# A change to a kernel

A Trainium2 kernel in raw Bass. Each change is traced through the code before it is run; then its result is given, and at the end why.

## The inputs

From the reference program:

~~~python
D_MODEL = 1024
BATCH = 1
SEQ = 512
DEPTH = 1
SSM_HEADDIM = 64
SSM_HEADS = 16
SSM_INNER = SSM_HEADS * SSM_HEADDIM
SSM_GROUPS = 2
SSM_HPG = SSM_HEADS // SSM_GROUPS
SSM_STATE = 64
CONV_K = 4
CHUNK = 128
CONV_DIM = SSM_INNER + 2 * SSM_GROUPS * SSM_STATE
ATT_HEADS = 8
ATT_HEADDIM = 128
ATT_INNER = ATT_HEADS * ATT_HEADDIM
Q_BLOCK = 128
N_BRANCHES = 2
EPS = 1e-6
IN_SPLITS = (SSM_INNER, CONV_DIM, SSM_HEADS, ATT_INNER, ATT_INNER, ATT_INNER, ATT_INNER, ATT_HEADS, N_BRANCHES * D_MODEL)
IN_COLS = int(sum(IN_SPLITS))
DEPTH_2 = 2
N_A = DEPTH_2 // 2
N_B = DEPTH_2 - N_A
N_HEADS = 16
HEAD_DIM = D_MODEL // N_HEADS
CONV_W = 31
FFN_DIM = 2816
FFN_CONV_W = 3
PLE_DIM = 256
LN_EPS = 1e-5
DN_ALPHA = (2.0 * DEPTH_2) ** 0.25
DN_BETA = (8.0 * DEPTH_2) ** -0.25
_drawn_inputs = setup_inputs
def setup_inputs(seed=0):
    out = dict(first_inputs(seed))
    for name, value in second_inputs(seed + 1).items():
        if name != "x":
            out[name + "_2"] = value
    return out
def setup_inputs(seed=0):
    import zlib
    import numpy as np
    out = dict(_drawn_inputs(seed))
    spreads = {}
    factors = {'b_ada': 8.0,
     'norm_w': 4.372,
     'conv_b': 25.32,
     'd_skip': 200.0,
     'ssm_norm_w': 6.897,
     'b_gate': 29.973,
     'a_pw1_b_2': 8.0,
     'a_dw_b_2': 6.556,
     'a_ln_g_2': 75.281,
     'a_ln_b_2': 70.806,
     'a_pw2_b_2': 24.338,
     'ffn_conv_b_2': 8.0}
    for name, (base, spread) in spreads.items():
        noise = np.random.default_rng([zlib.crc32(name.encode()), seed]).standard_normal(out[name].shape)
        drawn = base * np.exp(spread * noise) if base else spread * noise
        out[name] = __import__('jax').numpy.asarray(drawn.astype(out[name].dtype))
    for name, factor in factors.items():
        out[name] = (out[name] * factor).astype(out[name].dtype)
    return out
~~~

## The kernel

This version passes the check below. Parts that the changes do not touch are left out, as marked.

~~~python
from contextlib import ExitStack
import numpy as np
import concourse.bass as bass
from concourse import mybir
F32 = mybir.dt.float32
F32R = mybir.dt.float32r
BF16 = mybir.dt.bfloat16
ACT = mybir.ActivationFunctionType
ALU = mybir.AluOpType
AX_X = mybir.AxisListType.X
P = 128
D = 1024
T = 512
# ... lines 14 to 48 left out
STAGES = [("xbc", XBC_C // 2), ("q", 4), ("z", 4), ("k", 4), ("ssm_out", 8), ("v", 4), ("za", 4), ("att_out", 8),
          ("w_out", 4), ("pw1", 8), ("pw2", 4), ("gate0", 4), ("up0", FC), ("down0", 4 * DOWN_S),
# ... lines 51 to 77 left out
class Chain:
    def __init__(self, eng, sem):
        self.eng, self.sem, self.base, self.k = eng, sem, 0, 0
    def did(self, ins):
        ins.then_inc(self.sem, 1)
        self.k += 1
    def settle(self, but=0):
        self.eng.wait_ge(self.sem, self.base + self.k - but)
# ... lines 86 to 104 left out
def build(nc, w, w_ada, w_small, w_ple, p_t, x_t, par, out):
    with ExitStack() as ctx:
# ... lines 107 to 110 left out
        def sem(name):
            return ctx.enter_context(nc.semaphore(name))
# ... lines 113 to 122 left out
        HT = T // 2
        ACC = at("ACC", 188, [P, 2, 2, HT])
        S01 = at("S01", 188, [P, T])
        SQ = at("SQ", 192, [P, 2, T])
        VAR = at("VAR", 196, [P, 2, HT])
# ... lines 128 to 193 left out
        GX = small("GX", [P, KC])
        CSIL = small("CSIL", [P, KC])
        COLS = small("COLS", [P, 7])
        MEANC, ONEC, NEGC, EPS_LN, EPS_RMS, SGN, PAIRC = (COLS[:, i:i + 1] for i in range(7))
# ... lines 198 to 208 left out
        PS = ctx.enter_context(nc.psum_tensor("PS", [P, 8, T], F32))
# ... lines 210 to 221 left out
        act_own, dve_own, pool_own = sem("act_own"), sem("dve_own"), sem("pool_own")
# ... lines 223 to 232 left out
        xc_ready = sem("xc_ready")
        dt_ps, dt_u, dt_e, dt_w, dt_l, dt_x, dt_d, dt_rows = (sem(s) for s in (
            "dt_ps", "dt_u", "dt_e", "dt_w", "dt_l", "dt_x", "dt_d", "dt_rows"))
        tok_ps, tok_ready, bt_ps, bt_ready, cb_ps, cb_ready = (sem(s) for s in (
            "tok_ps", "tok_ready", "bt_ps", "bt_ready", "cb_ps", "cb_ready"))
        xt_ps, xt_used, e_ps, e_exp, ce_ready, st_ps, st_ready = (sem(s) for s in (
            "xt_ps", "xt_used", "e_ps", "e_exp", "ce_ready", "st_ps", "st_ready"))
        seg_ps, seg_ready, seg_exp, mt_ready, y_ps, y_used = (sem(s) for s in (
            "seg_ps", "seg_ready", "seg_exp", "mt_ready", "y_ps", "y_used"))
        zs_ready, yz_ready = sem("zs_ready"), sem("yz_ready")
        sig_ready = sem("sig_ready")
        lg_ready, nm_ready, p_exp, pn_ready, tr_ready, pt_ready, pv_done, ot_ready = (sem(s) for s in (
            "lg_ready", "nm_ready", "p_exp", "pn_ready", "tr_ready", "pt_ready", "pv_done", "ot_ready"))
        za_ready, ya_ready, ya_hi, ya_lo = (sem(s) for s in ("za_ready", "ya_ready", "ya_hi", "ya_lo"))
        mg_ready, mg_hi, mg_lo = sem("mg_ready"), sem("mg_hi"), sem("mg_lo")
        hc_hi, hc_lo, dw_hi, dw_lo, dg_ready, cp_ps, cv_ready, cv_sum = (sem(s) for s in (
            "hc_hi", "hc_lo", "dw_hi", "dw_lo", "dg_ready", "cp_ps", "cv_ready", "cv_sum"))
        sele_ready = sem("sele_ready")
        cs_ready, csx_hi, csx_lo = sem("cs_ready"), sem("csx_hi"), sem("csx_lo")
        ple_in, ple_hi, ple_lo, pg_ready, pg_used = (sem(s) for s in (
            "ple_in", "ple_hi", "ple_lo", "pg_ready", "pg_used"))
        gc_ready, sl_ready, ff_hi, ff_lo = (sem(s) for s in ("gc_ready", "sl_ready", "ff_hi", "ff_lo"))
        tri_ready = sem("tri_ready")
        sz_ps, sz_exp, sp_ready, sp_hi, sp_lo = (sem(s) for s in (
            "sz_ps", "sz_exp", "sp_ready", "sp_hi", "sp_lo"))
        tri_done, a_ready, sb_pv = (sem(s) for s in ("tri_done", "a_ready", "sb_pv"))
        so_hi, so_lo = sem("so_hi"), sem("so_lo")
        qk_hi = sem("qk_hi")
        s01_ready, m0_ps, d_ready, lsq_ready, lsq_used = (sem(s) for s in (
            "s01_ready", "m0_ps", "d_ready", "lsq_ready", "lsq_used"))
        half_done, st_acc, lst_ps, shift_sq, var_ready, lstd_ready = (sem(s) for s in (
            "half_done", "st_acc", "lst_ps", "shift_sq", "var_ready", "lstd_ready"))
        lt_ready, lhi_ready, ln_ready = sem("lt_ready"), sem("lhi_ready"), sem("ln_ready")
        out_ready, out_done = sem("out_ready"), sem("out_done")
        ADA_PARTS = (1, 0, 2)
        N_X, N_SSM, N_CONV = range(3)
        LN_OF = {N_CONV: 0}
        LN_AFTER = {"w_out": 0, "pw2": 1, "down0": 2, "wo": 3, "down1": 4}
        SHIFT_OF = {"pw2": 0, "down0": 1, "wo": 2, "down1": 3}
        D0 = {"w_out": 0, "pw2": 2, "down0": 5, "wo": 8, "down1": 11}
        NP = KC // 2
        KH = 4
        def cols(h):
            return slice(h * HT, (h + 1) * HT)
        def pair(t, p, cc=slice(0, T)):
            return t[:, 2 * p:2 * p + 2, cc]
        def per_group(stage):
            return DOWN_S if stage.startswith("down") else 1
        def last_bank(stage):
            return 2 * ((GROUP0[stage] + COUNT[stage] // per_group(stage) - (per_group(stage) == 1)) % 2)
        SIG0, _n = {}, 0
        for s in ("ssm_out", "att_out", "pw1", "gate0", "gate1"):
            SIG0[s] = _n
            _n += COUNT[s]
        K_PART = [range(0), range(0, 4), range(4, 8), range(0)]
        GATE_LAG = 3
        FIRST_LO = True
        def pe_taps(s):
            return PE_LAST if isinstance(s.val(), int) and s.val() == KC - 1 else PE_TAPS
        def ple_bank(layer, j):
            return 2 * ((GROUP0[f"gate{layer}"] + 1) % 2) if j % 2 else 6
        SB_OFF = {0: 0, 1: T, 3: T + 3 * P, 2: 2 * T}
        SB_PARTS = (slice(T, SBC), slice(0, T))
        block = ctx.enter_context(nc.Block())
        @block.gpsimd
        def _(pool):
# ... lines 299 to 306 left out
            for c, v in ((MEANC, 1.0 / D), (ONEC, 1.0), (NEGC, -1.0), (EPS_LN, LN_EPS), (EPS_RMS, RMS_EPS),
# ... lines 308 to 310 left out
            own.settle()
            own.did(nc.gpsimd.memset(SGN[32:64], -1.0))
            own.settle()
# ... lines 314 to 322 left out
            def ln_lo(stage):
                i = LN_AFTER[stage]
                for h in range(2):
                    for p in range(NP):
                        pool.wait_ge(lhi_ready, 2 * NP * i + NP * h + p + 1)
                        nc.gpsimd.tensor_tensor(pair(L, p, cols(h)), pair(X, p, cols(h)),
                                                pair(H, p, cols(h)).bitcast(F32), ALU.subtract).then_inc(ln_ready, 1)
            ln_lo("w_out")
            for m in range(KC):
                g = SLOT0["pw1"] + m + 1
                if m or not FIRST_LO:
                    pool.wait_ge(w_hi, g + 1)
                    pool.wait_ge(w_lo, g)
                    nc.gpsimd.tensor_tensor(WL[:, g % 2], RAW[:, g % 2], WH[:, g % 2].bitcast(F32),
                                            ALU.subtract).then_inc(w_lo, 1)
# ... lines 338 to 345 left out
                nc.gpsimd.tensor_tensor(HCL[:, m % 2, :], HC[:, m, :], HCH[:, m % 2, :].bitcast(F32),
                                        ALU.subtract).then_inc(hc_lo, 1)
# ... lines 348 to 374 left out
        def _(pe):
# ... lines 376 to 437 left out
            def norm(n):
                for m in range(KC):
                    pe.wait_ge(sq_ready, KC * n + m + 1)
                    nc.tensor.matmul(NB, MEANC.to_broadcast([P, P]), TT[:, m % 2, :], start=m == 0,
                                     stop=m == KC - 1).then_inc(sq_used, 1)
            def mean(n):
                pe.wait_ge(sum_ready, LN_OF[n] + 1)
                nc.tensor.matmul(MB, MEANC.to_broadcast([P, P]), TT[:, 2, :], start=True,
                                 stop=True).then_inc(mean_ready, 1)
            def ln_shift(stage):
                pe.wait_ge(s01_ready, SHIFT_OF[stage] + 1)
                nc.tensor.matmul(PS[:, 6, :], PAIRC.to_broadcast([P, P]), S01[:], start=True,
                                 stop=True).then_inc(m0_ps, 1)
            def ln_stats(stage, h):
                pe.wait_ge(st_acc, 2 * LN_AFTER[stage] + h + 1)
                if stage not in SHIFT_OF:
                    nc.tensor.matmul(PS[:, 4 + h, HT:T], MEANC.to_broadcast([P, P]), ACC[:, h, 1, :],
                                     start=True, stop=True).then_inc(lst_ps, 1)
                    return
                nc.tensor.matmul(PS[:, 4 + h, :], MEANC.to_broadcast([P, P]), ACC[:, h].rearrange("p a t -> p (a t)"),
# ... lines 458 to 492 left out
            def mixed(stage, units, ready):
                for j in range(COUNT[stage] - 1):
                    slot(Step(j), stage, units, ready if j == 0 else None,
                         midway=(lambda: ln_shift(stage)) if j == 1 and stage in SHIFT_OF else None)
# ... lines 497 to 560 left out
            def seg(h):
# ... lines 562 to 566 left out
                nc.tensor.matmul(ps, SEL[:, h:h + 1].to_broadcast([P, P]), CSX[:], start=True, stop=False)
                nc.tensor.matmul(ps, IDB[:], M_SSM[:].unsqueeze(1).to_broadcast([P, NT, P]), start=False,
# ... lines 569 to 601 left out
            def logits(i):
# ... lines 603 to 612 left out
                nc.tensor.matmul(ps[:, 0:n], SEL[:, 32 + h:33 + h].to_broadcast([P, P]), CSX[:, 0:n], start=False,
# ... lines 614 to 640 left out
            mixed("w_out", ((MH, ML), (MH, ML)), (mg_lo, lambda k: k + 1))
# ... lines 642 to 652 left out
            first_slot("pw1", "w_out", (hl, hl), True)
# ... lines 654 to 721 left out
            def tri(h):
# ... lines 723 to 725 left out
                for ex, ready in ((EXH[h % 2], sp_hi), (EXL[h % 2], sp_lo)):
                    pe.wait_ge(ready, 2 * h + 1)
                    for kc in (1, 2, 3, 0):
                        if kc == 0:
                            pe.wait_ge(ready, 2 * h + 2)
                        for jc in range(kc, NT):
                            o = SB_OFF[kc] + (jc - kc) * P
                            w = T - jc * P
                            lhs = TRIR[:, 0:P] if kc == jc else TRIR[:, P:P + 1].to_broadcast([P, P])
# ... lines 735 to 758 left out
        def _(act):
            own = Chain(act, act_own)
            a = nc.scalar.activation
            tables = nc.scalar.preload_act_table_set
# ... lines 763 to 779 left out
            def squares(n, src, ready=None):
                tables("sqrt_and_others")
# ... lines 782 to 788 left out
                a(TT[:, 2, :], NB, ACT.Sqrt, bias=EPS_LN if n in LN_OF else EPS_RMS).then_inc(std_ready, 1)
            def norm_hi(n, dst, hi, bias=None, func=ACT.Identity, ms=range(KC)):
                for m in ms:
                    act.wait_ge(t_ready, KC * n + m + 1)
                    if bias is None:
                        a(hi[:, m, :], dst[:, m, :], ACT.Copy).then_inc(hi_ready, 1)
                    else:
                        a(hi[:, m, :], dst[:, m, :], func, bias=bias(m))
                        a(dst[:, m, :], dst[:, m, :], func, bias=bias(m)).then_inc(hi_ready, 1)
# ... lines 798 to 801 left out
            a(AEXP[0:SSM_HEADS], PAR[0:SSM_HEADS, PCOL["a_log"]:PCOL["a_log"] + 1], ACT.Exp).then_inc(c_ready, 1)
# ... lines 803 to 809 left out
            for m in range(KC):
                act.wait_ge(t_ready, m + 1)
                a(H[:, m, :], XN[:, m, :], ACT.Identity, bias=ADAV[:, m:m + 1], scale=GX[:, m:m + 1])
                a(XN[:, m, :], XN[:, m, :], ACT.Identity, bias=ADAV[:, m:m + 1],
                  scale=GX[:, m:m + 1]).then_inc(hi_ready, 1)
# ... lines 815 to 820 left out
            tables("silu_and_others")
            slots("xbc", xbc, head=2, tail=1)
            act.wait_ge(dt_u, 2)
            a(SM[0:SMALL, 1, :], SM[0:SMALL, 1, :], ACT.Exp).then_inc(dt_e, 1)
            act.wait_ge(dt_w, 1)
            a(SM[0:SMALL, 3, :], SM[0:SMALL, 2, :], ACT.Ln).then_inc(dt_l, 1)
# ... lines 827 to 831 left out
            a(SM[0:SSM_HEADS, 1, :], SM[0:SSM_HEADS, 1, :], ACT.Exp).then_inc(dt_d, 1)
# ... lines 833 to 835 left out
            for r in range(HPG):
                act.wait_ge(e_ps, r + 1)
                a(EL[:, r, :], PS[:, 6 + r % 2, P - 1::P], ACT.Exp)
                a(CE[:, r, :], PS[:, 6 + r % 2, :], ACT.Exp).then_inc(e_exp, 1)
            def copy(stage, dst, m0, scale):
                def body(s, p):
                    evacuated(s, stage)
                    act.wait_ge(bank_free, s.val(1, GROUP0[stage]))
                    a(rows(dst, s.val(2, m0), 2), PS[:, 2 * p:2 * p + 2, :], ACT.Copy,
                      scale=scale).then_inc(bank_free, 1)
# ... lines 846 to 851 left out
            for h in range(SSM_HEADS):
# ... lines 853 to 857 left out
                a(MT[:, h % 2, :], MT[:, h % 2, :], ACT.Exp).then_inc(seg_exp, 1)
# ... lines 859 to 862 left out
            tables("silu_and_others")
# ... lines 864 to 866 left out
            def gates(stage, bias0, name):
                def body(s, p):
                    evacuated(s, stage)
                    a(TT[:, p, :], PS[:, 2 * p + 1, :], ACT.Sigmoid,
                      bias=dcol(name, s.val(1, bias0))).then_inc(sig_ready, 1)
# ... lines 872 to 894 left out
            tables("sigmoid_and_others")
            slots("ssm_out", gates("ssm_out", 0, "b_gate"))
            slots("v", v_copy("v", VTOK_F, 0), head=COUNT["v"])
            tables("exp_and_others")
# ... lines 899 to 922 left out
            for i in range(n + 2):
# ... lines 924 to 928 left out
                if i < n:
# ... lines 930 to 933 left out
                    a(TT[:, i % 4, 0:w_], PS[:, 4 + i % 2, 0:w_], ACT.Exp, bias=STAT[:, 0, i:i + 1],
                      accum_out=STAT[:, 1, i:i + 1]).then_inc(p_exp, 1)
                if i >= 2:
                    p_turned(i - 2)
                if i % NT == 1 and i // NT >= GATE_LAG and i < n:
                    gated_hi(i // NT - GATE_LAG)
            gated_hi(FOX_HEADS - GATE_LAG)
            za(COUNT["za"] - 1)
            for m in range(FOX_HEADS - GATE_LAG + 1, FOX_HEADS):
                gated_hi(m)
            tables("sigmoid_and_others")
            def att_out(s, p):
                gates("att_out", KC, "b_gate")(s, p)
                act.wait_ge(mg_ready, s.val(1, 1))
                a(rows(MH, s.val(), 1), rows(P1, s.val(), 1), ACT.Copy).then_inc(mg_hi, 1)
            slots("att_out", att_out)
            def ln_squares(stage, p):
                i = LN_AFTER[stage]
                if p == 0 and stage in SHIFT_OF:
                    act.wait_ge(d_ready, D0[stage] + 1)
                else:
                    act.wait_ge(bank_free, GROUP0[stage] + p + 1)
                if p:
                    act.wait_ge(lsq_used, 3 * i + p)
                a(SQ[:], pair(X, p), ACT.Square).then_inc(lsq_ready, 1)
            def ln_half_squares(stage, h):
                i = LN_AFTER[stage]
                act.wait_ge(d_ready, D0[stage] + (stage in SHIFT_OF) + h + 1)
                if h == 0:
                    act.wait_ge(lsq_used, 3 * i + 3)
# ... lines 964 to 970 stand in the diff
            g0 = SLOT0["w_out"]
            split_hi(Step(0), 1, g0 + 1)
            split_hi(Step(0), 1, g0 + 2)
            ln_squares("w_out", 0)
# ... lines 975 to 981 stand in the diff
            rms_hi("w_out", 0, 0)
            ln_half_squares("w_out", 1)
            rms_hi("w_out", 0, 1)
            rms_hi("w_out", 0, 2)
            rms_std("w_out", 1)
            rms_hi("w_out", 0, 3)
            split_hi(Step(0), 1, SLOT0["pw1"] + 1)
            for p in range(NP):
                rms_hi("w_out", 1, p)
            def load_ple(layer):
                act.dma_start(PWR[:], w_ple[layer]).then_inc(ple_in, 16)
                act.dma_start(PR[:], p_t[layer]).then_inc(ple_in, 16)
            def split_ple_hi(layer):
                act.wait_ge(ple_in, 32 * (layer + 1))
                a(WPH[:], PWR[:], ACT.Copy)
                a(PPH[:], PR[:], ACT.Copy).then_inc(ple_hi, 1)
            tables("sigmoid_and_others")
            a(DW[:, 0, :], col("dw_w", 0, PE_LAST * KC), ACT.Copy).then_inc(dw_hi, 1)
            def diagonals(s):
                p = s.odd()
                if not (isinstance(s.val(), int) and s.val() < 2):
                    act.wait_ge(cp_ps, s.val(1, -1))
                for part in range(2):
                    for k in range(pe_taps(s)):
                        m = s.val(1, k * KC)
                        w_ = DW[:, part, m:m + 1] if isinstance(m, int) else DW[:, part, bass.ds(m, 1)]
                        ins = a(DG[:, p, part, k, :], IDENT[:], ACT.Identity, scale=w_.bitcast(F32))
                ins.then_inc(dg_ready, 1)
            def pw1(s, p):
                if isinstance(s.val(), int) and s.val() == 0:
                    act.wait_ge(dw_lo, 1)
                diagonals(s)
                gates("pw1", KC, "pw1_b")(s, p)
                act.wait_ge(bank_free, s.val(1, GROUP0["pw1"] + 1))
                q = s.odd()
                a(HCH[:, q:q + 1, :], rows(HC, s.val(), 1), ACT.Copy).then_inc(hc_hi, 1)
            slots("pw1", pw1, head=2, tail=2, split_first=False)
            act.wait_ge(sum_ready, LN_OF[N_CONV] + 1)
            load_ple(0)
            squares(N_CONV, CV, (cen_ready, KC * LN_OF[N_CONV]))
            tables("silu_and_others")
            norm_hi(N_CONV, CV, YH, lambda m: col("ln_b", m), ACT.Silu)
            split_ple_hi(0)
            def ln_std(stage, h):
# ... lines 1026 to 1032 stand in the diff
                    own.did(a(X[:, m, cols(h)], X[:, m, cols(h)], ACT.Identity, bias=b(m), scale=g(m)))
                own.settle()
                a(pair(H, p, cols(h)), pair(X, p, cols(h)), ACT.Copy).then_inc(lhi_ready, 1)
            def mixed(stage, ahead=lambda: None):
                g0 = SLOT0[stage]
                split_hi(Step(0), 1, g0 + 1)
                split_hi(Step(0), 1, g0 + 2)
                ln_squares(stage, 0)
                split_hi(Step(0), 1, g0 + 3)
                ahead()
# ... lines 1043 to 1049 stand in the diff
            def feed_forward(layer, mix):
                def ple(j):
                    act.wait_ge(pg_ready, KC // 2 * layer + j + 1)
                    b = ple_bank(layer, j)
                    a(PO[:, 2 * j:2 * j + 2, :], PS[:, b:b + 2, :], ACT.Copy).then_inc(pg_used, 1)
                mg, mb = (lambda m: col("mix_g", KC * layer + m)), (lambda m: col("mix_b", KC * layer + m))
                ln_out(mix, 0, 0, mg, mb)
                ln_half_squares(mix, 1)
                ln_out(mix, 0, 1, mg, mb)
                ple(0)
                ln_out(mix, 0, 2, mg, mb)
                ple(1)
                ln_std(mix, 1)
                ln_out(mix, 0, 3, mg, mb)
                split_hi(Step(0), 1, SLOT0[f"gate{layer}"] + 1)
                ln_out(mix, 1, 0, mg, mb)
                ple(2)
                ln_out(mix, 1, 1, mg, mb)
                ple(3)
                ln_out(mix, 1, 2, mg, mb)
                ln_out(mix, 1, 3, mg, mb)
                gate = f"gate{layer}"
                def gate_body(s, p):
                    evacuated(s, gate)
                    act.wait_ge(bank_free, s.val(1, GROUP0[gate]))
                    a(TT[:, 0:2, :], PS[:, 2 * p:2 * p + 2, :], ACT.Sigmoid).then_inc(sig_ready, 1)
                tables("sigmoid_and_others")
                slots(gate, gate_body, head=COUNT[gate], split_first=False)
                up = f"up{layer}"
                def up_body(s, p):
                    act.wait_ge(gc_ready, s.val(1, FC * layer + 1))
                    a(TT[:, p, :], TT[:, 3, :], ACT.Silu).then_inc(sl_ready, 1)
                    act.wait_ge(bank_free, s.val(1, GROUP0[up] + 1))
                    a(rows(FH, s.val(), 1), TT[:, 3:4, :], ACT.Copy).then_inc(ff_hi, 1)
                tables("silu_and_others")
                slots(up, up_body)
                down = f"down{layer}"
                g0 = SLOT0[down]
                for n in range(DOWN_S + 1):
                    split_hi(Step(0), 1, g0 + n + 1)
                ln_squares(down, 0)
                for n in range(DOWN_S + 1, 2 * DOWN_S + 1):
                    split_hi(Step(0), 1, g0 + n + 1)
                ln_squares(down, 1)
                for n in range(2 * DOWN_S + 1, 3 * DOWN_S + 1):
# ... lines 1095 to 1101 stand in the diff
            feed_forward(0, "pw2")
            og, ob = (lambda m: col("out_g", m)), (lambda m: col("out_b", m))
            ln_out("down0", 0, 0, og, ob)
            ln_half_squares("down0", 1)
            ln_out("down0", 0, 1, og, ob)
            ln_out("down0", 0, 2, og, ob)
            ln_std("down0", 1)
            ln_out("down0", 0, 3, og, ob)
            split_hi(Step(0), 1, SLOT0["q1"] + 1)
            for p in range(NP):
                ln_out("down0", 1, p, og, ob)
            def q1_hi(s, p):
                evacuated(s, "q1")
                for u in range(2):
                    for half in range(2):
                        ins = a(QHH[64 * half:64 * half + 64, 4 * s.first + u:4 * s.first + 4:2, :],
                                PS[64 * u:64 * u + 64, 2 * p:2 * p + 2, :], ACT.Copy, scale=float(SB_DIM ** -0.5))
                ins.then_inc(qk_hi, 1)
            def k1_hi(s, p):
                evacuated(s, "k1")
                for u in range(2):
                    ins = a(KS[64 * u:64 * u + 64, 4 * s.first + u:4 * s.first + 4:2, :],
                            PS[64 * u:64 * u + 64, 2 * p:2 * p + 2, :], ACT.Copy)
                ins.then_inc(qk_hi, 1)
            slots("q1", q1_hi, head=COUNT["q1"], split_first=False)
            slots("k1", k1_hi, head=COUNT["k1"])
            act.wait_ge(bank_free, GROUP0["v1"])
            slots("v1", v_copy("v1", VTOK, V_GROUPS), head=COUNT["v1"])
            tables("natural_log_exp_and_others")
            def weights(h):
                flat = PS[:, 4 * (h % 2):4 * (h % 2) + 3, :].rearrange("p b t -> p (b t)")[:, 0:SBC]
                act.wait_ge(tri_done, h + 1)
                a(EX[h % 3][:], flat, ACT.Exp).then_inc(a_ready, 1)
# ... lines 1135 to 1138 left out
            for i in range(SB_HEADS + 2):
                if i < SB_HEADS:
# ... lines 1141 to 1145 left out
                    own.did(a(ex[:], flat, ACT.Exp))
                    own.settle()
                    for cc in SB_PARTS:
                        a(ex[:, cc], ex[:, cc], ACT.Ln, bias=1.0).then_inc(sz_exp, 1)
# ... lines 1150 to 1157 left out
            def finished(h, p):
                act.wait_ge(lt_ready, 2 * NP * LN_AFTER["down1"] + NP * h + p + 1)
                for m in (2 * p, 2 * p + 1):
                    a(X[:, m, cols(h)], X[:, m, cols(h)], ACT.Identity, bias=col("out_b", KC + m),
                      scale=col("out_g", KC + m)).then_inc(out_ready, 1)
# ... lines 1163 to 1171 left out
        def _(dve):
# ... lines 1173 to 1175 left out
            def split_lo(s, mul, g):
# ... lines 1177 to 1180 left out
                v.tensor_tensor(WL[:, p], RAW[:, p], WH[:, p].bitcast(F32), ALU.subtract).then_inc(w_lo, 1)
# ... lines 1182 to 1193 left out
            def norm_out(n, src, dst, g, hi=None, lo=None, ms=range(KC)):
                if 0 in ms:
                    dve.wait_ge(std_ready, n + 1)
                    own.did(v.reciprocal(acc, acc))
                    own.settle()
                def low(m):
                    dve.wait_ge(hi_ready, KC * n + m + 1)
                    v.tensor_tensor(lo[:, m, :], dst[:, m, :], hi[:, m, :].bitcast(F32),
                                    ALU.subtract).then_inc(h_ready, 1)
# ... lines 1203 to 1209 left out
            def center(n, src):
                dve.wait_ge(mean_ready, LN_OF[n] + 1)
                for m in range(KC):
                    v.tensor_tensor(src[:, m, :], src[:, m, :], MB, ALU.subtract).then_inc(cen_ready, 1)
# ... lines 1214 to 1219 left out
            v.tensor_tensor(SWL[:], SWR[:], SWH[:].bitcast(F32), ALU.subtract).then_inc(sw_lo, 1)
            for k in range(KC):
                if k == 4:
                    dve.wait_ge(std_ready, N_X + 1)
                    own.did(v.reciprocal(acc, acc))
                    own.settle()
# ... lines 1226 to 1232 left out
                own.settle()
# ... lines 1234 to 1248 left out
            own.settle()
            own.did(v.tensor_scalar(GX[:], ADAV[:, KC:2 * KC], 1.0, None, ALU.add))
            modulation(0)
            own.settle()
            v.tensor_tensor(GX[:], GX[:], col("norm_w", 0, KC), ALU.mult).then_inc(ada_ready, 1)
            for m in range(KC):
                dve.wait_ge(hi_ready, m + 1)
                v.tensor_tensor(L[:, m, :], XN[:, m, :], H[:, m, :].bitcast(F32), ALU.subtract).then_inc(h_ready, 1)
# ... lines 1257 to 1259 left out
            for g in range(SSM_GROUPS):
                ins = v.tensor_copy(SELE[:, :, g * 64:g * 64 + 64], sel[:, g, :].unsqueeze(2).to_broadcast([P, HPG, 64]))
            ins.then_inc(sele_ready, 1)
            def xbc(s, p):
                evacuated(s, "xbc")
                for tap in range(CONV_K):
# ... lines 1266 to 1280 left out
                    if tap < CONV_K - 1:
                        own.settle()
# ... lines 1283 to 1297 left out
            own.settle()
            own.did(v.reciprocal(T0, T0))
            own.did(v.tensor_tensor(T1, T1, E, ALU.mult))
            own.settle()
            own.did(v.tensor_tensor(T0, T0, E, ALU.mult))
            dve.wait_ge(dt_l, 1)
            own.settle()
            own.did(v.tensor_tensor(T0, T0, LN1, ALU.mult))
            own.settle()
            own.did(v.tensor_tensor(T0, T0, T1, ALU.add))
            own.settle()
            own.did(v.scalar_tensor_tensor(LN1, U, 0.0, T0, ALU.max, ALU.add))
            own.settle()
            S = slice(0, SSM_HEADS)
            own.did(v.tensor_scalar(T2[S], LN1[S], AEXP[S], -1.0, ALU.mult, ALU.mult))
            own.settle()
            for c in range(NT):
                cc = slice(c * P, (c + 1) * P)
                own.did(v.tensor_tensor_scan(CS[S, cc], ONEC[S].to_broadcast([SSM_HEADS, P]), T2[S, cc], 0.0, ALU.mult,
                                             ALU.add))
            Fr = slice(32, 32 + FOX_HEADS)
            v.tensor_tensor_scan(CS[Fr, :], ONEC[Fr].to_broadcast([FOX_HEADS, T]), SM[Fr, 3, :], 0.0, ALU.mult,
                                 ALU.add).then_inc(cs_ready, 1)
            own.settle()
            cs = CS[S, :].rearrange("h (c t) -> h c t", c=NT)
            v.tensor_tensor(SM[S, 1, :].rearrange("h (c t) -> h c t", c=NT),
                            cs[:, :, P - 1:P].to_broadcast([SSM_HEADS, NT, P]), cs, ALU.subtract).then_inc(dt_x, 1)
            dve.wait_ge(csx_hi, 1)
            v.tensor_tensor(CSX[64:P], CS[0:64], CSX[0:64].bitcast(F32), ALU.subtract).then_inc(csx_lo, 1)
# ... lines 1327 to 1332 left out
            for i in range(2 * NT):
# ... lines 1334 to 1338 left out
                def scaled(dst, which):
                    return v.tensor_tensor(dst[:, c, fs].rearrange("p (h d) -> p h d", d=SSM_P), ps,
                                           TOK[:, which, c, hs].unsqueeze(2).to_broadcast([P, 8, SSM_P]), ALU.mult)
# ... lines 1342 to 1349 left out
            for c in range(NT - 1):
# ... lines 1351 to 1353 left out
                else:
                    own.did(v.tensor_tensor(ST[:, c, :].rearrange("p (r d) -> p r d", d=SSM_P),
                                            ST[:, c - 1, :].rearrange("p (r d) -> p r d", d=SSM_P),
                                            EL[:, :, c:c + 1].to_broadcast([P, HPG, SSM_P]), ALU.mult))
                    own.settle()
                    v.tensor_tensor(ST[:, c, :], ST[:, c, :], PS[:, 5, :], ALU.add).then_inc(st_ready, 1)
                dve.wait_ge(st_ready, c + 1)
            def seg(h):
# ... lines 1362 to 1364 left out
                v.tensor_tensor(MT[:, h % 2, :].rearrange("p (c t) -> p c t", c=NT),
                                PS[:, 6 + h % 2, :].rearrange("p (c t) -> p c t", c=NT),
                                TOK[:, 0, :, h:h + 1].to_broadcast([P, NT, P]), ALU.subtract).then_inc(seg_ready, 1)
# ... lines 1368 to 1408 left out
            def gated_lo(m):
                dve.wait_ge(ya_hi, m + 1)
                v.tensor_tensor(YLA[:, m, :], QK[:, m, :], YH[:, m, :].bitcast(F32), ALU.subtract).then_inc(ya_lo, 1)
# ... lines 1412 to 1414 left out
            def half_lo(g, half):
# ... lines 1416 to 1418 left out
                ins = v.tensor_tensor(WL[:, g % 2, u], RAW[:, g % 2, u], WH[:, g % 2, u].bitcast(F32), ALU.subtract)
                if half:
                    ins.then_inc(w_lo, 1)
            for i in range(n + 1):
                if i % KC in (3, 4) and i < n:
                    half_lo(SLOT0["za"] + i // KC + 1, i % KC - 3)
                if i < n:
# ... lines 1426 to 1428 left out
                    own.settle()
                    v.tensor_scalar(STAT[:, 0, i:i + 1], STAT[:, 2, i:i + 1], -1.0, None, ALU.mult).then_inc(nm_ready, 1)
                if i:
# ... lines 1432 to 1435 left out
                    own.did(v.reciprocal(STAT[:, 2, j:j + 1], STAT[:, 1, j:j + 1]))
                    own.settle()
# ... lines 1438 to 1456 left out
            def att_out(s, p):
                earlier_free(s, "att_out")
                dve.wait_ge(sig_ready, s.val(1, SIG0["att_out"] + 1))
                ins = v.tensor_tensor(TT[:, p:p + 1, :], PS[:, 2 * p:2 * p + 1, :], TT[:, p:p + 1, :], ALU.mult)
                free(s, "att_out", ins)
                dve.wait_ge(bank_free, s.val(1, GROUP0["att_out"] + 1))
                p1 = rows(P1, s.val(), 1)
                v.tensor_tensor(p1, p1, TT[:, p:p + 1, :], ALU.add).then_inc(mg_ready, 1)
                dve.wait_ge(mg_hi, s.val(1, 1))
                v.tensor_tensor(rows(ML, s.val(), 1), p1, rows(MH, s.val(), 1).bitcast(F32),
                                ALU.subtract).then_inc(mg_lo, 1)
            slots("att_out", att_out)
            halves = lambda t: t.rearrange("p (h t) -> p h t", h=2)
            def squared(stage, p, start=False):
                i = LN_AFTER[stage]
                dve.wait_ge(lsq_ready, 5 * i + p + 1)
                s0, s1 = halves(SQ[:, 0, :]), halves(SQ[:, 1, :])
                sq = ACC[:, :, 1, :]
                if start:
                    v.tensor_tensor(sq, s0, s1, ALU.add).then_inc(lsq_used, 1)
                    return
                dve.wait_ge(lsq_used, 3 * i + p)
                own.did(v.tensor_tensor(sq, sq, s0, ALU.add))
                own.settle()
                v.tensor_tensor(sq, sq, s1, ALU.add).then_inc(lsq_used, 1)
            def ln_half_sums(stage, h):
                i, acc_ = LN_AFTER[stage], ACC[:, h, 1, :]
                dve.wait_ge(lsq_ready, 5 * i + 4 + h)
                dve.wait_ge(lsq_used, 3 * i + 3)
# ... lines 1486 to 1494 stand in the diff
                for u in range(2):
                    m = 2 * j + u
                    ins = v.scalar_tensor_tensor(X[:, m, :], PS[:, bank + u, :], ADAV[:, 2 * KC + m:2 * KC + m + 1],
                                                 X[:, m, :], ALU.mult, ALU.add)
                ins.then_inc(bank_free, 1)
            def w_out_half(h):
                if h == 0:
                    dve.wait_ge(half_done, LN_AFTER["w_out"] + 1)
                else:
                    dve.wait_ge(slot_done, SLOT0["w_out"] + COUNT["w_out"])
                for u in range(2):
                    m = 2 * NP - 2 + u
                    ins = v.scalar_tensor_tensor(X[:, m, cols(h)], PS[:, last_bank("w_out") + h, cols(u)],
                                                 ADAV[:, 2 * KC + m:2 * KC + m + 1], X[:, m, cols(h)], ALU.mult, ALU.add)
                ins.then_inc(d_ready, 1)
            def rms_scale(h, p):
                own.settle()
                ins = None
                for m in (2 * p, 2 * p + 1):
                    if ins and (h, p) == (0, 1):
                        ins.then_inc(bank_free, 1)
                    ins = v.scalar_tensor_tensor(X[:, m, cols(h)], X[:, m, cols(h)], col("final_norm_w", m),
                                                 PS[:, 4 + h, HT:T], ALU.mult, ALU.mult)
                ins.then_inc(lt_ready, 1)
            own.settle()
            split_lo(Step(0), 1, SLOT0["w_out"] + 1)
            w_out(0)
            split_lo(Step(0), 1, SLOT0["w_out"] + 2)
            squared("w_out", 0, start=True)
            w_out(1)
            split_lo(Step(0), 1, SLOT0["w_out"] + 3)
            squared("w_out", 1)
            w_out(2)
            split_lo(Step(0), 1, SLOT0["w_out"] + 4)
# ... lines 1529 to 1542 stand in the diff
            dve.wait_ge(dw_hi, 1)
            v.tensor_tensor(DW[:, 1, :], col("dw_w", 0, PE_LAST * KC), DW[:, 0, :].bitcast(F32),
                            ALU.subtract).then_inc(dw_lo, 1)
            def taps_added(s, ahead):
                dve.wait_ge(cp_ps, s.val(1, 1 - ahead))
                cv = rows(CV, s.val(1, -ahead), 1)
                q = s.odd(1, -ahead)
                v.tensor_tensor(cv, cv, PS[:, 6 + q:7 + q, :], ALU.add).then_inc(cv_ready, 1)
            def pw1(s):
                p = s.odd(1, GROUP0["pw1"])
                dve.wait_ge(sig_ready, s.val(1, SIG0["pw1"] + 1))
                free(s, "pw1", v.scalar_tensor_tensor(rows(HC, s.val(), 1)[:, :, PAD:PAD + T],
                                                      PS[:, 2 * p:2 * p + 1, :], dcol("pw1_b", s.val()),
                                                      TT[:, p:p + 1, :], ALU.add, ALU.mult))
                dve.wait_ge(bank_free, s.val(1, GROUP0["pw1"] + 1))
                hc = rows(HC, s.val(), 1)
                dsts = (PS[:, 4:5, :], PS[:, 5:6, :])
                taps = DW_K - pe_taps(s)
                cv = rows(CV, s.val(), 1)
                for n in range(taps):
                    k = pe_taps(s) + n
                    w_ = dcol("dw_w", s.val(1, k * KC))
                    src, dst = hc[:, :, k:k + T], dsts[n % 2]
                    if n == 0:
                        own.did(v.tensor_scalar(dst, src, w_, dcol("dw_b", s.val()), ALU.mult, ALU.add))
                    elif n == 1:
                        own.did(v.tensor_scalar(dst, src, w_, None, ALU.mult))
                    else:
                        own.settle(1)
                        own.did(v.scalar_tensor_tensor(cv if n == taps - 2 else dst, src, w_, dst, ALU.mult, ALU.add))
                own.settle()
# ... lines 1574 to 1576 left out
            own.settle()
# ... lines 1578 to 1581 left out
            own.settle()
# ... lines 1583 to 1591 left out
            def split_ple_lo(layer):
                dve.wait_ge(ple_hi, layer + 1)
                own.did(v.tensor_tensor(WPL[:], PWR[:], WPH[:].bitcast(F32), ALU.subtract))
                v.tensor_tensor(PPL[:], PR[:], PPH[:].bitcast(F32), ALU.subtract).then_inc(ple_lo, 1)
            split_ple_lo(0)
            def ln_front(stage, first=1.0, ahead=lambda: None):
                i, per, g0, b0 = LN_AFTER[stage], per_group(stage), SLOT0[stage], GROUP0[stage]
                shift = PS[:, 6, :].unsqueeze(1).to_broadcast([P, 2, T])
# ... lines 1600 to 1612 left out
                own.settle()
# ... lines 1614 to 1618 left out
                dve.wait_ge(m0_ps, SHIFT_OF[stage] + 1)
                v.tensor_tensor(pair(X, 0), pair(X, 0), shift, ALU.subtract).then_inc(d_ready, 1)
                for p in range(1, NP):
                    if first != 1.0:
                        own.did(v.scalar_tensor_tensor(pair(X, p), pair(X, p), first, shift, ALU.mult, ALU.subtract))
                    else:
                        own.did(v.tensor_tensor(pair(X, p), pair(X, p), shift, ALU.subtract))
                splits(per + 1, 2 * per)
                own.settle()
# ... lines 1628 to 1637 left out
                for m in (4, 5):
                    own.settle()
                    own.did(v.tensor_tensor(sums, sums, halves(X[:, m, :]), ALU.add))
                splits(3 * per, 3 * per + 1)
                squared(stage, 2)
                if per > 1:
                    splits(3 * per + 1, 4 * per - 1)
                    dve.wait_ge(slot_done, g0 + 4 * per - 1)
                    group(3)
                    splits(4 * per - 1, 4 * per)
            def ln_half(stage, h):
                i, per = LN_AFTER[stage], per_group(stage)
                x, acc_ = pair(X, NP - 1, cols(h)), ACC[:, h, 0, :]
                if h == 0:
                    dve.wait_ge(half_done, i + 1)
                else:
                    dve.wait_ge(slot_done, SLOT0[stage] + COUNT[stage])
                own.settle()
                v.tensor_tensor(x, x, PS[:, last_bank(stage) + h, :].rearrange("p (u t) -> p u t", u=2),
                                ALU.add).then_inc(d_ready, 1)
                dve.wait_ge(d_ready, D0[stage] + 2 + h)
                ins = v.tensor_tensor(acc_, acc_, X[:, 2 * NP - 2, cols(h)], ALU.add)
                if h:
                    ins.then_inc(bank_free, 1)
                    dve.wait_ge(bank_free, GROUP0[stage] + COUNT[stage] // per + (per > 1))
                else:
                    own.did(ins)
                    own.settle()
                own.did(v.tensor_tensor(acc_, acc_, X[:, 2 * NP - 1, cols(h)], ALU.add))
            def ln_var(stage, h):
                dve.wait_ge(shift_sq, 2 * SHIFT_OF[stage] + h + 1)
                v.tensor_tensor(VAR[:, h], PS[:, 4 + h, HT:T], VAR[:, h], ALU.subtract).then_inc(var_ready, 1)
            def ln_center(h, p):
                x = pair(X, p, cols(h))
                own.did(v.tensor_tensor(x, x, PS[:, 4 + h, 0:HT].unsqueeze(1).to_broadcast([P, 2, HT]), ALU.subtract))
            def ln_scale(h, p):
                x = pair(X, p, cols(h))
                own.settle()
                v.tensor_tensor(x, x, PS[:, 4 + h, HT:T].unsqueeze(1).to_broadcast([P, 2, HT]),
                                ALU.mult).then_inc(lt_ready, 1)
            def ln_back(stage):
                ln_half(stage, 0)
# ... lines 1680 to 1686 stand in the diff
                ln_scale(0, 1)
                ln_half_sums(stage, 1)
                ln_center(0, 2)
                ln_scale(0, 2)
                ln_center(0, 3)
# ... lines 1692 to 1698 stand in the diff
                    ln_scale(1, p)
            ln_front("pw2")
            def feed_forward(layer, mix):
                ln_back(mix)
                gate = f"gate{layer}"
                def gate_body(s, p):
                    dve.wait_ge(sig_ready, s.val(1, SIG0[gate] + 1))
                    dve.wait_ge(pg_used, s.val(1, COUNT[gate] * layer + 1))
                    own.did(v.tensor_tensor(TT[:, 0:2, :], TT[:, 0:2, :], rows(PO, s.val(2), 2), ALU.mult))
                    own.settle()
                    x = rows(X, s.val(2), 2)
                    free(s, gate, v.scalar_tensor_tensor(x, x, ALPHA, TT[:, 0:2, :], ALU.mult, ALU.add))
                slots(gate, gate_body, per=1, head=COUNT[gate])
                up = f"up{layer}"
                def up_body(s, p):
                    evacuated(s, up)
                    gate_ps = PS[:, 2 * p + 1:2 * p + 2, :]
                    c = TT[:, 3:4, :]
                    if not (isinstance(s.val(), int) and s.val(1, layer) == 0):
                        dve.wait_ge(ff_lo, s.val(1, FC * layer))
                    for d in range(FCONV_K):
                        w_ = dcol("fconv_w", s.val(1, (layer * FCONV_K + FCONV_K - 1 - d) * FC))
                        if d == 0:
                            own.did(v.tensor_scalar(c, gate_ps, w_, dcol("fconv_b", s.val(1, layer * FC)), ALU.mult,
                                                    ALU.add))
                            own.settle()
                        else:
                            ins = v.scalar_tensor_tensor(c[:, :, d:T], gate_ps[:, :, 0:T - d], w_, c[:, :, d:T],
                                                         ALU.mult, ALU.add)
                            if d == FCONV_K - 1:
                                ins.then_inc(gc_ready, 1)
                            else:
                                own.did(ins)
                                own.settle()
# ... lines 1733 to 1735 left out
                    v.tensor_tensor(rows(FL, s.val(), 1), c, rows(FH, s.val(), 1).bitcast(F32),
                                    ALU.subtract).then_inc(ff_lo, 1)
# ... lines 1738 to 1741 left out
            def q1_lo(s, p):
                dve.wait_ge(qk_hi, s.first + 1)
                for u in range(2):
                    r = slice(64 * u, 64 * u + 64)
                    ins = v.scalar_tensor_tensor(QL[r, 2 * s.first:2 * s.first + 2, :], PS[r, 2 * p:2 * p + 2, :],
                                                 float(SB_DIM ** -0.5),
                                                 QHH[r, 4 * s.first + u:4 * s.first + 4:2, :].bitcast(F32),
                                                 ALU.mult, ALU.subtract)
                free(s, "q1", ins)
            def k1_lo(s, p):
                dve.wait_ge(qk_hi, COUNT["q1"] + s.first + 1)
                for u in range(2):
                    r, other = slice(64 * u, 64 * u + 64), slice(64 - 64 * u, 128 - 64 * u)
                    hs = slice(4 * s.first + u, 4 * s.first + 4, 2)
                    ins = v.tensor_tensor(KS[other, hs, :], PS[r, 2 * p:2 * p + 2, :], KS[r, hs, :].bitcast(F32),
                                          ALU.subtract)
# ... lines 1758 to 1761 left out
            for i in range(SB_HEADS + 2):
                if i < SB_HEADS:
# ... lines 1764 to 1773 left out
                    for n, cc in enumerate(SB_PARTS):
                        dve.wait_ge(sp_hi, 2 * i + n + 1)
                        v.tensor_tensor(EXL[i % 2][:, cc], ex[:, cc], EXH[i % 2][:, cc].bitcast(F32),
                                        ALU.subtract).then_inc(sp_lo, 1)
                if i >= 2:
# ... lines 1779 to 1781 left out
                    v.tensor_tensor(SYL[pb:pb + 64, h // 2, :], PS[pb:pb + 64, 4 * (h % 2) + 3, :],
                                    SYH[pb:pb + 64, h // 2, :].bitcast(F32), ALU.subtract).then_inc(so_lo, 1)
# ... lines 1784 to 1791 left out
def _slots(i):
# ... lines 1793 to 1795 left out
    both = lambda a, b: [(_unit(a, j), _unit(b, j)) for j in range(a.shape[1] // P)]
# ... lines 1797 to 1803 left out
    parts = [pairs(cut(XBC0, XBC)), pairs(cut(Q0, D)), pairs(cut(Z0, D)), pairs(cut(K0, D)),
             both(i["w_proj_ssm"], cut(G0, D)), tokens(cut(V0, D)), pairs(cut(ZA0, D)), both(i["w_proj_att"], cut(G0 + D, D)),
             pairs(i["w_out"]), both(pw1[:, 0:D], pw1[:, D:2 * D]), pairs(i["a_pw2_w_2"][0])]
# ... lines 1807 to 1854 left out
~~~

## The check

Each version is built for the chip and then run in the instruction-level simulator with its race detector on. The run must end, and the outputs must be finite and agree with the reference within bounds. A version can fail by a data race, a semaphore race, a deadlock, NaN or inf, wrong values, a read of memory that it has not written, or a refusal by the build. The simulator fills memory that was never written with NaN and refuses most reads of bytes that still belong to an earlier tile.

## Change 1, to the kernel above

~~~diff
--- before.py
+++ after.py
@@ -964,7 +964,9 @@
                 a(SQ[:, :, cols(h)], pair(X, NP - 1, cols(h)), ACT.Square).then_inc(lsq_ready, 1)
             def rms_std(stage, h):
                 act.wait_ge(lst_ps, 2 * LN_AFTER[stage] + h + 1)
-                a(VAR[:, h], PS[:, 4 + h, HT:T], ACT.Sqrt, bias=EPS_RMS).then_inc(lstd_ready, 1)
+                own.did(a(VAR[:, h], PS[:, 4 + h, HT:T], ACT.Ln, bias=EPS_RMS))
+                own.settle()
+                a(PS[:, 4 + h, HT:T], VAR[:, h], ACT.Exp, scale=-0.5).then_inc(lstd_ready, 1)
             def rms_hi(stage, h, p):
                 act.wait_ge(lt_ready, 2 * NP * LN_AFTER[stage] + NP * h + p + 1)
                 a(pair(H, p, cols(h)), pair(X, p, cols(h)), ACT.Copy).then_inc(lhi_ready, 1)
@@ -975,7 +977,7 @@
             split_hi(Step(0), 1, g0 + 3)
             ln_squares("w_out", 1)
             split_hi(Step(0), 1, g0 + 4)
-            tables("sqrt_and_others")
+            tables("natural_log_exp_and_others")
             ln_squares("w_out", 2)
             ln_half_squares("w_out", 0)
             rms_std("w_out", 0)
@@ -1026,7 +1028,9 @@
                 act.wait_ge(lst_ps, 2 * LN_AFTER[stage] + h + 1)
                 a(VAR[:, h], PS[:, 4 + h, 0:HT], ACT.Square).then_inc(shift_sq, 1)
                 act.wait_ge(var_ready, 2 * SHIFT_OF[stage] + h + 1)
-                a(VAR[:, h], VAR[:, h], ACT.Sqrt, bias=EPS_LN).then_inc(lstd_ready, 1)
+                own.did(a(VAR[:, h], VAR[:, h], ACT.Ln, bias=EPS_LN))
+                own.settle()
+                a(PS[:, 4 + h, HT:T], VAR[:, h], ACT.Exp, scale=-0.5).then_inc(lstd_ready, 1)
             def ln_out(stage, h, p, g, b):
                 act.wait_ge(lt_ready, 2 * NP * LN_AFTER[stage] + NP * h + p + 1)
                 for m in (2 * p, 2 * p + 1):
@@ -1043,7 +1047,7 @@
                 ln_squares(stage, 1)
                 ln_squares(stage, 2)
                 split_hi(Step(0), 1, g0 + 4)
-                tables("sqrt_and_others")
+                tables("natural_log_exp_and_others")
                 ln_half_squares(stage, 0)
                 ln_std(stage, 0)
             mixed("pw2")
@@ -1095,7 +1099,7 @@
                     split_hi(Step(0), 1, g0 + n + 1)
                 ln_squares(down, 2)
                 split_hi(Step(0), 1, g0 + 3 * DOWN_S + 2)
-                tables("sqrt_and_others")
+                tables("natural_log_exp_and_others")
                 split_hi(Step(0), 1, g0 + 4 * DOWN_S)
                 ln_half_squares(down, 0)
                 ln_std(down, 0)
@@ -1486,9 +1490,8 @@
                 own.did(v.tensor_tensor(acc_, acc_, SQ[:, 0, cols(h)], ALU.add))
                 own.settle()
                 v.tensor_tensor(acc_, acc_, SQ[:, 1, cols(h)], ALU.add).then_inc(st_acc, 1)
-            def ln_recip(stage, h):
+            def ln_rstd(stage, h):
                 dve.wait_ge(lstd_ready, 2 * LN_AFTER[stage] + h + 1)
-                own.did(v.reciprocal(PS[:, 4 + h, HT:T], VAR[:, h]))
             def w_out(j):
                 bank = 2 * ((GROUP0["w_out"] + j) % 2)
                 dve.wait_ge(slot_done, SLOT0["w_out"] + j + 1)
@@ -1529,14 +1532,14 @@
             squared("w_out", 2)
             w_out_half(0)
             ln_half_sums("w_out", 0)
-            ln_recip("w_out", 0)
+            ln_rstd("w_out", 0)
             rms_scale(0, 0)
             w_out_half(1)
             rms_scale(0, 1)
             ln_half_sums("w_out", 1)
             rms_scale(0, 2)
             rms_scale(0, 3)
-            ln_recip("w_out", 1)
+            ln_rstd("w_out", 1)
             for p in range(NP):
                 rms_scale(1, p)
             own.did(v.memset(HC[:, :, 0:PAD], 0.0))
@@ -1680,7 +1683,7 @@
                 ln_half_sums(stage, 0)
                 ln_var(stage, 0)
                 ln_center(0, 0)
-                ln_recip(stage, 0)
+                ln_rstd(stage, 0)
                 ln_scale(0, 0)
                 ln_half(stage, 1)
                 ln_center(0, 1)
@@ -1692,7 +1695,7 @@
                 ln_scale(0, 3)
                 ln_var(stage, 1)
                 ln_center(1, 0)
-                ln_recip(stage, 1)
+                ln_rstd(stage, 1)
                 ln_scale(1, 0)
                 for p in range(1, NP):
                     ln_center(1, p)
~~~

### Trace

1. The hunks in order.
- `rms_std`: one Sqrt into VAR becomes Ln from `PS[:, 4 + h, HT:T]` into `VAR[:, h]`, an `act_own` settle, then Exp with scale -0.5 into `PS[:, 4 + h, HT:T]`, which increments `lstd_ready`.
- The w_out table preload becomes `natural_log_exp_and_others`.
- `ln_std`: the Sqrt in VAR becomes Ln in VAR, a settle, then Exp into `PS[:, 4 + h, HT:T]`.
- The preloads in `mixed` and `feed_forward` change likewise.
- `ln_recip` becomes `ln_rstd`. Only the `lstd_ready` wait stays; the DVE reciprocal and its `own.did` go.
- All callers in w_out and `ln_back` are renamed.

2. Values. The old result was 1/sqrt(v + eps). The new one is exp(-0.5 * ln(v + eps)), the same quantity. Both biases keep their column: `EPS_RMS` in `rms_std`, `EPS_LN` in `ln_std`. The Trainium skill's ScalarE page gives func(scale * in + bias), so -0.5 multiplies the logarithm. Measured exp error is at most 165 ULP over [1,2), about 2e-5, a small term. The argument of Ln is the argument Sqrt had, so no new domain problem appears for a positive v + eps.

3. Operands and tables. The Exp output is PSUM fp32, 256 columns, starting at byte 1024 of bank 4 or 5, and ScalarE may write 4-byte elements there. The set has both exp and ln. Copy and Identity are fillers in every set. Square is not named for it on the page, but counts among the cheap functions. `rms_std("w_out", 1)` runs before the sigmoid preload. `ln_std(mix, 1)` runs before the gate's preload. `ln_std(down, 1)` for down0 precedes q1. No printed table switch falls between the new preloads and these uses.

4. Is Ln to Exp ordered inside ScalarE? `own.did(a(VAR...Ln...))` increments `act_own`, `own.settle()` waits for the full count, and Exp comes after. Each call adds exactly 1 to the chain. The in-place Ln in `ln_std` follows `var_ready`, signalled by the DVE subtract that wrote VAR. This read-after-write closes.

5. w_out, h = 0. `lst_ps` reaches 1, Ln reads bank 4, Exp overwrites columns 256..511 of bank 4, and `lstd_ready` becomes 1. DVE does `w_out_half(0)` on `last_bank("w_out")` (bank 0 or 2), then `ln_half_sums` in SBUF, then waits `lstd_ready >= 1`, then `rms_scale(0, 0)` reads bank 4. No DVE access to bank 4 is open during the Exp. For h = 1, DVE runs `rms_scale(0, 3)` on bank 4 while ScalarE is in bank 5. Different banks, so this case is clean.

6. Does removing the reciprocal's `own.did` uncover an X dependency? `rms_scale(0, 0)` reads X rows 0 and 1, written by `w_out(0)`. That writer's `bank_free` fed `ln_squares`, the statistics, and finally `lstd_ready`. Pair 3 is covered through `d_ready` into `ln_half_squares`. `ln_scale` still settles `ln_center`, whose instruction is in the DVE chain. The waits that the old reciprocal had before it all remain.

7. Semaphore counts. `lstd_ready` still gains one per half: w_out gives 1 and 2, pw2 gives 3 and 4, and so on; the wait is `2 * LN_AFTER[stage] + h + 1`. Nothing waits on the removed DVE count by a literal number in the printed lines. `ln_rstd` waits where `ln_recip` did, so no new cycle arises.

8. LN stage pw2, h = 0, bank 4. PE writes the whole bank: columns 0..255 the mean shift, 256..511 the mean square. ScalarE squares `PS[:, 4, 0:HT]` and raises `shift_sq`. DVE `ln_var` reads `PS[:, 4, HT:T]`, writes VAR, and raises `var_ready` to 1. The Exp write to columns 256..511 comes after that wait, so the ln_var read is ordered and no byte is lost.

9. What does DVE do right after `var_ready`? The printed order is `ln_var(stage, 0)`, `ln_center(0, 0)`, `ln_rstd(stage, 0)`, `ln_scale(0, 0)`. `ln_center(0, 0)` reads `PS[:, 4 + h, 0:HT]`, all 128 partitions of bank 4, for 2 * 256 elements. It stands after the increment ScalarE waits for and before the wait for `lstd_ready`. Before the change, ScalarE's work in this window was Sqrt from VAR to VAR, SBUF only, and bank 4 was written by DVE itself. Now ScalarE writes bank 4 in the same window.

10. Is there any edge from `ln_center(0, 0)` to the Exp? The Exp waits on `act_own` only, plus `var_ready` before the Ln. `ln_center` increments `dve_own`, which ScalarE does not wait for here. In the other direction, DVE meets `lstd_ready` only after issuing the center. So neither is ordered before the other. The bytes are disjoint (0..1023 against 1024..2047 of the bank), but the skill's PSUM page makes the unit bank × quadrant: a VectorE read and a ScalarE write of one bank in the same quadrants collide even at disjoint columns.

11. Can they overlap in time? The center costs about (120 + 512) / 0.96 = 658 ns. Ln over 256 columns costs about (224 + 256) / 1.2 = 400 ns, then semaphore latency, then Exp begins near 450 to 550 ns. Its window reaches the center's end. The overlap is plausible, and by ordering alone it is unprotected.

12. The same holds for h = 1: `ln_var(stage, 1)`, `ln_center(1, 0)` on bank 5, and Exp into bank 5. It repeats for down0, wo and down1. The passing code keeps engines bank-apart in the visible places: half results are read from `last_bank(stage) + h`, and statistics sit in bank `4 + h`.

13. VAR and bank reuse. Exp reads `VAR[:, h]`; the next stage's write to it is by ScalarE, far behind `lt_ready`. The next PE write of banks 4 and 5 has to follow the DVE scale reads, which follow the Exp through `lstd_ready`. The guards for the next use of those banks are partly left out, but the last reader is unchanged.

14. Weighing. Values, tables, counts and the w_out path hold. The one unordered pair is `ln_center(h, 0)` reading bank 4 + h against the new ScalarE Exp writing that bank, first met in pw2 with h = 0. The forecast is a data race in the form of a PSUM bank conflict. The remaining doubt is whether the detector judges by bank or only by overlapping bytes; by bytes alone this version would pass.

Verdict before the run: it fails with a data race (chance of passing: 42 in 100).

### Result

The version failed with a data race.

~~~text
PsumBankConflict: PSUM bank conflict (core 0): Activation WRITE(PS) and the earlier DVE READ(PS) both use PSUM bank 4, partitions 0-31, and nothing orders them: the earlier instruction is DVE instruction #722 and engine Activation is only synchronized with DVE instructions through #721.
Prior Instruction I-11566 : DVE TensorTensor out=[dt.float32@X_49_set:[[4096, 128], [512, 2], [1, 256]]] in=[dt.float32@X_49_set:[[4096, 128], [512, 2], [1, 256]], dt.float32@PS_set+2048:[[4096, 128], [0, 2], [1, 256]]] op=AluOpType.subtract  update:S[dve_own]++1
Current Instruction I-8695 : ACT Activation wait:S[act_own]>=3 out=[dt.float32@PS_set+2304:[[4096, 128], [1, 256]]] in=[dt.float32@VAR_60_set:[[512, 128], [1, 256]], 0, -0.5, 0] func=ActivationFunctionType.Exp  update:S[lstd_ready]++1
~~~

## Trying a fix

Steps 9 and 10 found it: DVE #722 is `ln_center(0, 0)`, while `var_ready` covers only #721, `ln_var`. The repair must put the center before that increment but after the `shift_sq` wait. Doing so inside `ln_var` also mends bank 5, step 12.

~~~diff
--- before.py
+++ after.py
@@ -1670,4 +1670,5 @@
             def ln_var(stage, h):
                 dve.wait_ge(shift_sq, 2 * SHIFT_OF[stage] + h + 1)
+                ln_center(h, 0)
                 v.tensor_tensor(VAR[:, h], PS[:, 4 + h, HT:T], VAR[:, h], ALU.subtract).then_inc(var_ready, 1)
             def ln_center(h, p):
@@ -1683,5 +1684,4 @@
                 ln_half_sums(stage, 0)
                 ln_var(stage, 0)
-                ln_center(0, 0)
                 ln_rstd(stage, 0)
                 ln_scale(0, 0)
@@ -1695,5 +1695,4 @@
                 ln_scale(0, 3)
                 ln_var(stage, 1)
-                ln_center(1, 0)
                 ln_rstd(stage, 1)
                 ln_scale(1, 0)
~~~

The center now precedes the `ln_var` subtract that raises `var_ready`, so the wait before Ln also orders the Exp behind that bank read. The `shift_sq` wait still keeps it behind PE's write and ScalarE's Square. Counts in `dve_own` and `var_ready` are unchanged, and no wait is added. What remains is a later fault hidden by this one, such as a left-out guard on banks 4 and 5, or the accuracy of Ln and Exp. Chance of passing: 87 in 100.

The patched version passed the check.

The run confirms that both halves, banks 4 and 5, now pass with the new Exp kept; the patched version was not run on a chip. The patch cures the fault, since `var_ready` now follows the first center. It gives up the overlap of that center with the Ln, although only the Exp had to wait. The sentence "The repair must put the center before that increment" is too strong. A further signal from DVE after the center, waited for by ScalarE between the Ln and the Exp, would order the pair too. No run tested the two halves apart.

## Why change 1 failed

The deciding rule is bank by quadrant, from the Trainium skill's PSUM page: a VectorE read and a ScalarE write of one bank and quadrant must be ordered even where their columns are disjoint.

In the kernel before the change, ScalarE's Sqrt stayed in VAR and DVE's own reciprocal wrote the bank, so the two accesses came from one engine, with disjoint bytes. A chip is exposed too: the skill gives error 1004 and mostly wrong data for a read colliding with a ScalarE write. The overlap itself is not run.

The trace in hindsight. The forecast was right, and step 10 decided it. Step 12's "The passing code keeps engines bank-apart in the visible places" is false: in bank 4 + h ScalarE's Square and DVE's `ln_var` both read, kept apart in time by `shift_sq`. The Square part of step 3 was a guess ("counts among the cheap functions"). Step 12's wo repetition and step 13's guards rest partly on left-out lines. Step 11's 658 ns and 400 ns recompute from the skill's cycle table, but no run timed the overlap. The result settles step 14's doubt: the detector objects to the shared bank though the bytes do not overlap. The pass of the patched version bears out this much of the weighing: values and counts hold.

To carry over. When a result that one engine wrote to PSUM is moved to another engine, list every access by the other engines to that bank and quadrant, whatever columns they touch, and check that each is ordered with the new write. Look first at the old writer's accesses between the last signal that the new writer waits for and the old writer's next wait on the new writer.
